# A change to a kernel

A Trainium2 kernel in raw Bass. Each change is traced through the code before it is run; then its result is given, and at the end why.

## The inputs

From the reference program:

~~~python
D_MODEL = 1024
BATCH = 1
SEQ = 512
DEPTH = 1
DEC_BATCH = 8
DEC_SEQ = 4
PAST_LEN = 4096
PAGE_SIZE = 128
MIX_WIDTH = D_MODEL
HGRN_WIDTH = MIX_WIDTH // 2
HGRN_HEADS = 4
HGRN_HEAD_DIM = HGRN_WIDTH // HGRN_HEADS
HGRN_KEY_DIM = 128
HGRN_KEY_WIDTH = HGRN_HEADS * HGRN_KEY_DIM
CONV_DIM = MIX_WIDTH - HGRN_WIDTH
CONV_GROUPS = 8
CONV_K = 3
IN_SIZES = [HGRN_KEY_WIDTH, HGRN_KEY_WIDTH, HGRN_WIDTH, HGRN_WIDTH,
            CONV_DIM, CONV_DIM, CONV_DIM]
N_IN = sum(IN_SIZES)
N_EXPERTS = 16
N_EXPERT_GROUPS = 4
EXPERTS_PER_GROUP = N_EXPERTS // N_EXPERT_GROUPS
TOP_K = 2
EXPERT_FF = 512
CHUNK = 64
ALPHA = (2 * DEPTH) ** 0.25
BETA = (8 * DEPTH) ** -0.25
LN_EPS = 1e-5
RMS_EPS = 1e-6
kernel_name = "hgrn2_shortconv_parallel_moe_decoder_step"
_drawn_inputs = setup_inputs
def setup_inputs(seed: int = 0) -> dict:
    key = jax.random.key(seed)
    ks = jax.random.split(key, 20)
    nrm = jax.random.normal
    f32 = jnp.float32
    return {
        "x_prompt": nrm(ks[0], (BATCH, SEQ, D_MODEL), f32),
        "x_sample": nrm(ks[1], (DEC_BATCH, DEC_SEQ, D_MODEL), f32),
        "state_hgrn": 0.5 * nrm(ks[2], (DEPTH, DEC_BATCH, HGRN_HEADS, HGRN_KEY_DIM, HGRN_HEAD_DIM), f32),
        "state_conv": nrm(ks[3], (DEPTH, DEC_BATCH, CONV_K - 1, CONV_DIM), f32),
        "w_in": nrm(ks[4], (DEPTH, D_MODEL, N_IN), f32) * D_MODEL ** -0.5,
        "w_out": nrm(ks[5], (DEPTH, MIX_WIDTH, D_MODEL), f32) * (MIX_WIDTH ** -0.5 * BETA),
        "lower_bounds": nrm(ks[6], (DEPTH, HGRN_KEY_WIDTH), f32),
        "hgrn_norm_g": 1.0 + 0.02 * nrm(ks[7], (DEPTH, HGRN_WIDTH), f32),
        "conv_w": nrm(ks[8], (DEPTH, CONV_K, CONV_DIM), f32) * CONV_K ** -0.5,
        "conv_norm_g": 1.0 + 0.02 * nrm(ks[9], (DEPTH, CONV_DIM), f32),
        "ln1_g": 1.0 + 0.02 * nrm(ks[10], (DEPTH, D_MODEL), f32),
        "ln1_b": 0.02 * nrm(ks[11], (DEPTH, D_MODEL), f32),
        "ln2_g": 1.0 + 0.02 * nrm(ks[12], (DEPTH, D_MODEL), f32),
        "ln2_b": 0.02 * nrm(ks[13], (DEPTH, D_MODEL), f32),
        "w_router": nrm(ks[14], (D_MODEL, N_EXPERTS), f32) * D_MODEL ** -0.5,
        "router_bias": 0.01 * nrm(ks[15], (N_EXPERTS,), f32),
        "w_gate": nrm(ks[16], (DEPTH, N_EXPERTS, D_MODEL, EXPERT_FF), f32) * D_MODEL ** -0.5,
        "w_up": nrm(ks[17], (DEPTH, N_EXPERTS, D_MODEL, EXPERT_FF), f32) * D_MODEL ** -0.5,
        "w_down": nrm(ks[18], (DEPTH, N_EXPERTS, EXPERT_FF, D_MODEL), f32) * (EXPERT_FF ** -0.5 * BETA),
    }
def setup_inputs(seed=0):
    import zlib
    import numpy as np
    out = dict(_drawn_inputs(seed))
    spreads = {}
    factors = {'ln2_g': 8.329, 'ln2_b': 7.927, 'router_bias': 3.388, 'hgrn_norm_g': 4.1}
    for name, (base, spread) in spreads.items():
        noise = np.random.default_rng([zlib.crc32(name.encode()), seed]).standard_normal(out[name].shape)
        drawn = base * np.exp(spread * noise) if base else spread * noise
        out[name] = __import__('jax').numpy.asarray(drawn.astype(out[name].dtype))
    for name, factor in factors.items():
        out[name] = (out[name] * factor).astype(out[name].dtype)
    return out
~~~

## The kernel

This version passes the check below. Parts that the changes do not touch are left out, as marked.

~~~python
from contextlib import ExitStack
import numpy as np
import concourse.bass as bass
from concourse import mybir
F32 = mybir.dt.float32
F32R = mybir.dt.float32r
U8 = mybir.dt.uint8
I32 = mybir.dt.int32
BF16 = mybir.dt.bfloat16
U32 = mybir.dt.uint32
ALU = mybir.AluOpType
ACT = mybir.ActivationFunctionType
AX = mybir.AxisListType.X
P = 128
D = 1024
KT = D // P
SEQ, DB, DS = 512, 8, 4
NS = DB * DS
T = SEQ + NS
HT = T // 2
NTT = (T + P - 1) // P
H = 4
# ... lines 23 to 28 left out
NWO = D // CW
# ... lines 30 to 33 left out
NOV = 8
NBLK = E + NOV
# ... lines 36 to 49 left out
C_ID, C_TRI, C_ONE, C_SEL, C_RST, C_SM = 0, 128, 256, 384, 416, 416 + T
C_QM = C_SM + 90
C_IO = C_QM + DB * NS
C_N = C_IO + P
SM_E16, SM_G4, SM_VAL, SM_SEQ, SM_TOK, SM_BLK = 0, 16, 20, 25, 33, 38
def constants():
# ... lines 56 to 62 left out
    t = np.arange(T)
    c[:, C_RST:C_RST + T] = np.where(t < SEQ, t % P != 0, (t - SEQ) % DS != 0)
    s = c[:, C_SM:]
    s[:, SM_E16:SM_E16 + E] = E - np.arange(E)
    s[:, SM_BLK:SM_BLK + NBLK + 1] = P * np.arange(NBLK + 1)
    s[:, SM_TOK:SM_TOK + NTT] = np.arange(NTT)[None, :] * P + p[:, None]
    c[:, C_IO:C_IO + P] = np.arange(P)[None, :]
    s[:, SM_G4:SM_G4 + TOPG] = TOPG - np.arange(TOPG)
    s[:, SM_VAL:SM_VAL + NTT] = (np.arange(NTT)[None, :] * P + p[:, None]) < T
# ... lines 72 to 79 left out
def build(nc, a):
    ctx = ExitStack()
    def sem(name):
        return ctx.enter_context(nc.semaphore(name))
    with ctx:
        x1_dram = nc.dram_tensor("x1_by_token", (T, D), F32, kind="Internal").ap()
        yg_dram = nc.dram_tensor("y_by_slot", (NBLK * P, D), F32, kind="Internal").ap()
        FW = 35472
        FA = ctx.enter_context(nc.sbuf_tensor("FA", [P, FW], F32))
# ... lines 89 to 91 left out
        ids = ctx.enter_context(nc.sbuf_tensor("ids", [P, NBLK], I32))
        slot_i = ctx.enter_context(nc.sbuf_tensor("slot_i", [P, 2 * NTT], I32))
        bank = [ctx.enter_context(nc.psum_tensor(f"bank{i}", [P, 512], F32)) for i in range(8)]
        def fa(off, n):
            return FA[:, off:off + n]
        const = fa(0, C_N)
        ident, tri = const[:, C_ID:C_ID + P], const[:, C_TRI:C_TRI + P]
        ones = const[:, C_ONE:C_ONE + P]
        groups = const[:, C_SEL:C_SEL + 32].rearrange("p (j g) -> p j g", j=4)
        reset = const[:, C_RST:C_RST + T]
        groups_t = const[0:8, C_RST:C_RST + 4 * P].rearrange("p (j c) -> p j c", j=4)
        small = const[:, C_SM:C_SM + 90]
# ... lines 104 to 111 left out
        raw += [fa(68 * K, 2048), fa(68 * K + 2 * H * T, 2048)]
        s0 = fa(32 * K, 4096).rearrange("p (b h v) -> p b h v", b=DB, h=H)
        A0 = 48 * K
        xn = fa(A0, NTT * D).rearrange("p (t n) -> p t n", t=NTT)
# ... lines 116 to 118 left out
        heads = lambda off: fa(off, H * T).rearrange("p (h t) -> p h t", h=H)
        q, k, b = heads(Q0), heads(Q0 + H * T), heads(Q0 + 2 * H * T)
        Z0 = Q0 + 3 * H * T
        z = heads(Z0)
        yc = heads(Z0)
        E0 = Z0 + H * T
        ex = [heads(E0), heads(E0 + H * T)]
        AT0 = E0 + 2 * H * T
        att = fa(AT0, H * NC * P).rearrange("p (h c t) -> p h c t", h=H, c=NC)
        att_s = fa(AT0 + H * NC * P, H * NS).rearrange("p (h t) -> p h t", h=H)
        U0 = AT0 + H * NC * P + H * NS
# ... lines 130 to 135 left out
        k_tok = fa(E0 + H * T, H * NC * P).rearrange("p (h c k) -> p h c k", h=H, c=NC)
        state = fa(E0, NC * H * P).rearrange("p (c h v) -> p c h v", c=NC, h=H)
        k_tok_s = fa(Q0 + H * T, 512).rearrange("p (h k) -> p h k", h=H)
        v_msk = fa(Q0 + H * T + 512, DB * P).rearrange("p (b v) -> p b v", b=DB)
        h_gain = fa(Q0 + H * T + 1536, 512)
        B0 = Q0 + 2 * H * T
# ... lines 142 to 144 left out
        r_conv = fa(B0 + 1024, T)[0:8, :]
        xr = fa(E0, NTT * D).rearrange("p (t n) -> p t n", t=NTT)
        ln = fa(Q0, 4 * D).rearrange("p (i n) -> p i n", i=4)
        x1T = [fa(U0, 2 * D).rearrange("p (k t) -> p k t", k=KT),
               fa(B0, 2 * D).rearrange("p (k t) -> p k t", k=KT),
# ... lines 150 to 153 left out
        off_blk = fa(B0 + 1024, 2 * NTT * NBLK).rearrange("p (s b) -> p s b", s=2 * NTT)
        in_blk = half(B0 + 1536, 2 * 2 * NTT * NBLK).rearrange("p (s i b) -> p s i b", s=2 * NTT, i=2)
        H0 = Z0 + 1024 + KT * NS
        tri_h, ones_h, iota_h, choice = half(H0, P), half(H0 + 64, P), half(H0 + 128, P), half(H0 + 192, NTT * E + E)
        row = half(H0 + 256, 2 * NTT)
# ... lines 159 to 164 stand in the diff
            fa(28 * K, NTT * D).rearrange("p (t n) -> p t n", t=NTT)
        split = [[RA[:, (8 * (2 * s + w)) * K:(8 * (2 * s + w) + 8) * K] for w in range(2)] for s in range(3)]
        xT = [RA[:, 32 * K + w * KT * T:32 * K + (w + 1) * KT * T].rearrange("p (k t) -> p k t", k=KT)
              for w in range(2)]
        xgT = [[RA[:, (48 + 8 * par + 4 * w) * K:(52 + 8 * par + 4 * w) * K].rearrange("p (k t) -> p k t", k=KT)
# ... lines 170 to 196 left out
                                                       sem("o_transposed"), sem("o_hi"), sem("o_lo"))
        s_xr, s_lnp, s_lnp2, s_wr = sem("residual_in"), sem("ln1_params_in"), sem("ln2_params_in"), sem("router_in")
        s_xr0 = sem("residual_zeroed")
        s_w, s_wc = sem("mix_out"), sem("mix_added")
        s_var, s_std, s_xgn, s_x1 = sem("ln_var"), sem("ln_std"), sem("ln_scaled"), sem("ln_out")
# ... lines 202 to 207 stand in the diff
        m_xg = [sem(f"moe_x_in{i}") for i in range(2)]
        m_t, m_th, m_tl = sem("moe_x_transposed"), sem("moe_xT_hi"), sem("moe_xT_lo")
        m_hi, m_lo, m_use = sem("moe_hi"), sem("moe_lo"), sem("moe_chunk_used")
        m_sg, m_h, m_ht, m_hh, m_hl = sem("moe_silu"), sem("moe_h"), sem("moe_h_transposed"), sem("moe_hT_hi"), sem("moe_hT_lo")
        m_ya, m_yd = sem("moe_y_act"), sem("moe_y_dve")
# ... lines 213 to 250 left out
        def tok(tt):
            return slice(tt * P, min((tt + 1) * P, T))
# ... lines 253 to 279 left out
        def gate_count(bi):
            return 2 if isinstance(bi, int) and bi == 0 else 6 * bi + 0
        def up_count(bi):
            return 4 if isinstance(bi, int) and bi == 0 else 6 * bi + 4
        def down_count(bi):
            if isinstance(bi, int) and bi == E - 1:
# ... lines 286 to 289 left out
        def count_of(bi, j):
            if isinstance(bi, int) and bi == 0:
                return {0: 1, 1: 2, 4: 3, 5: 4}[j]
            if isinstance(bi, int) and bi == E:
                return 6 * E - 2 + j - 1
            return 6 * bi + j - 1
        def slot_free_count(bi, j):
            if isinstance(bi, int) and bi == 0:
                return 1 if j == 5 else None
            if isinstance(bi, int) and bi == 1 and j < 3:
                return 2 + j
            if isinstance(bi, int) and bi == E:
# ... lines 302 to 305 left out
        def used_count(bi, j):
            if isinstance(bi, int) and bi == 0:
                return {0: 1, 1: 2, 4: 3, 5: 4}[j]
            if isinstance(bi, int) and bi == E:
                return 6 * E - 2 + j - 1
            return 6 * bi + j - 1
        def split_slot(bi, j):
            if isinstance(bi, int) and bi == 0:
                return {0: 2, 1: 0, 4: 1, 5: 2}[j]
            if isinstance(bi, int) and bi == E:
# ... lines 316 to 318 left out
        def _(sp):
            sp.dma_start(const[:, C_ID:C_ID + P], a["const_f32"][:, C_ID:C_ID + P]).then_inc(s_id, 16)
# ... lines 321 to 339 left out
            sp.dma_start(const[:, C_TRI:C_N], a["const_f32"][:, C_TRI:C_N]).then_inc(s_const, 16)
# ... lines 341 to 356 left out
            sp.dma_start(h_gain, a["hgrn_norm_g"].broadcast_to([P, 512])).then_inc(s_hg, 16)
# ... lines 358 to 362 left out
            sp.dma_start(xr[:, 0:4, :], a["x_prompt"][0].rearrange("(t p) n -> p t n", p=P)).then_inc(s_xr, 16)
            sp.dma_start(xr[0:NS, 4, :], a["x_sample"].rearrange("b t n -> (b t) n")).then_inc(s_xr, 16)
            for i, name in enumerate(("ln1_g", "ln1_b")):
                sp.dma_start(ln[:, i, :], a[name].broadcast_to([P, D])).then_inc(s_lnp, 16)
            sp.wait_ge(s_cl, 4)
            sp.dma_start(wr, a["w_router"].rearrange("(k p) e -> p k e", p=P)).then_inc(s_wr, 16)
            sp.dma_start(rt[:, 448:464], a["router_bias"].unsqueeze(0).broadcast_to([P, E])).then_inc(s_wr, 16)
            sp.wait_ge(s_s0n, 2 * H)
            sp.dma_start(a["out_hgrn_sample"][0].rearrange("b h k v -> k b h v"), s0).then_inc(s_sto, 16)
            for i, name in ((2, "ln2_g"), (3, "ln2_b")):
                sp.dma_start(ln[:, i, :], a[name].broadcast_to([P, D])).then_inc(s_lnp2, 16)
            w_gu = [a["w_gate"][0], a["w_up"][0]]
            def gu_src(which, e, c):
                w = w_gu[which][e] if isinstance(e, int) else w_gu[which][bass.ds(e, 1)].squeeze(0)
                return w[c * 512:(c + 1) * 512, :].rearrange("(p t) n -> p (t n)", t=4)
            def d_src(e, c):
                w = a["w_down"][0][e] if isinstance(e, int) else a["w_down"][0][bass.ds(e, 1)].squeeze(0)
# ... lines 380 to 398 left out
            load(2, source(4, 0, None))
            sp.wait_ge(s_on, NTT)
            for tt in range(NTT):
                sp.wait_ge(s_x1, tt + 1)
                rows = P if tt < 4 else NS
                sp.dma_start(x1_dram[tt * P:tt * P + rows, :], xr[0:rows, tt, :]).then_inc(s_x1s, 16)
# ... lines 405 to 411 stand in the diff
                for s in range(3, 3 + RING):
                    moe_loads(RING * i + s, s)
            moe_loads(E - 1, E - 1)
            moe_loads(E, E, (2, 3))
            sp.wait_ge(s_slot, 3)
            n_over = sp.value_load(itab[0:1, 0:1], min_val=0, max_val=NOV)
# ... lines 418 to 426 left out
            for tt in range(NTT):
# ... lines 428 to 431 left out
                if tt < 4:
                    sp.dma_start(a["out_prompt"][0, tt * P:(tt + 1) * P, :], xr[:, tt, :]).then_inc(s_out, 16)
                else:
                    sp.dma_start(a["out_sample"].rearrange("b t n -> (b t) n"), xr[0:NS, tt, :]).then_inc(s_out, 16)
# ... lines 436 to 440 left out
        def _(pool):
            nc.gpsimd.memset(fa(32 * K, D), 0.0).then_inc(s_zero, 1)
            pool.wait_ge(s_zero, 1)
            pool.wait_ge(s_xl, 2 * NTT)
            fill_src = fa(32 * K, D).unsqueeze(1).broadcast_to([P, NOV, D])
            pool.wait_ge(s_lo, 2)
            pool.dma_start(yg_dram[E * P:NBLK * P, :].rearrange("(b p) n -> p b n", p=P), fill_src).then_inc(s_fill, 16)
            def exponents(l):
                L, n = 1 << l, T if l < SLEVELS else SEQ
# ... lines 450 to 453 left out
                mb = mid.broadcast_to(list(bl.shape))
# ... lines 455 to 460 left out
            for (c0, c1, w) in ((0, SEQ, P), (SEQ, T, DS)):
                bv = b[:, :, c0:c1].rearrange("p h (c t) -> p h c t", t=w)
                dv = ex[0][:, :, c0:c1].rearrange("p h (c t) -> p h c t", t=w)
                last = nc.gpsimd.tensor_tensor(dv, bv[:, :, :, w - 1:w].broadcast_to(list(bv.shape)), bv, ALU.subtract)
# ... lines 465 to 467 left out
            seq_cols = const[:, C_QM:C_QM + DB * NS].rearrange("p (b t) -> p b t", b=DB)
            for h in range(H):
                last = nc.gpsimd.tensor_tensor(q_msk[:, h], q[:, h, SEQ:T].unsqueeze(1).broadcast_to([P, DB, NS]), seq_cols, ALU.mult)
            last.then_inc(s_qm, 1)
            pool.wait_ge(s_hg, 16)
            for o in (NCH - 2, NCH - 1):
                half = slice((o % 2) * CW, (o % 2) * CW + CW)
                pool.wait_ge(s_eva, act_tiles.index(tiles_of(o)[-1]) + 1)
                nc.gpsimd.tensor_tensor(sg[:, 0:4, half], sg[:, 0:4, half],
                                        h_gain[:, half].unsqueeze(1).broadcast_to([P, 4, CW]), ALU.mult)
                nc.gpsimd.tensor_tensor(sg[0:NS, 4, half], sg[0:NS, 4, half], h_gain[0:NS, half], ALU.mult).then_inc(s_sg, 1)
            seq_mask = small[0:NS, SM_SEQ:SM_SEQ + DB].unsqueeze(2).broadcast_to([NS, DB, P])
            def mask_values(h):
                nc.gpsimd.tensor_tensor(v_msk[0:NS], v_tok[0:NS, 4, h * P:(h + 1) * P].unsqueeze(1).broadcast_to([NS, DB, P]),
# ... lines 482 to 485 left out
            nc.gpsimd.memset(xr[:, 4, :], 0.0).then_inc(s_xr0, 1)
            for h in range(1, H):
                pool.wait_ge(s_sus, 2 * h)
                mask_values(h)
            def gather(bi, par):
                pool.indirect_dma_start(
                    out=xg[par], out_offset=None, in_=x1_dram,
# ... lines 493 to 501 stand in the diff
                pool.wait_ge(m_ya, bi + 1)
                pool.wait_ge(m_yd, bi + 1)
                pool.dma_start(y_slot[bi], ysb[par]).then_inc(m_st[par], 16)
            def step(bi, par):
                pool.wait_ge(m_t, bi)
                if bi < E - 1:
                    gather(bi + 1, 1 - par)
# ... lines 509 to 517 left out
            with pool.If(0 < n_over):
                for v in range(NOV):
                    with pool.If(v < n_over):
                        pool.wait_ge(m_t, E + v)
                        gather(E + v, v % 2)
# ... lines 523 to 530 left out
            for tt in range(NTT - 1):
                pool.wait_ge(s_fs, tt + 1)
                nc.gpsimd.tensor_tensor(xr[:, tt, :], xr[:, tt, :], ln[:, 3, :], ALU.add).then_inc(s_yp, 1)
# ... lines 534 to 536 left out
        def _(act):
            chain = [0]
            def link(ins):
                chain[0] += 1
                ins.then_inc(s_ac, 1)
                act.wait_ge(s_ac, chain[0])
# ... lines 543 to 561 left out
            def evacuate(o):
                for n in tiles_of(o):
# ... lines 564 to 575 left out
                    cols = [(pb[:, 0:HT], slice(0, HT)), (ps[:, 0:HT], slice(HT, T))]
# ... lines 577 to 590 left out
            for o in range(NCH + 1):
# ... lines 592 to 602 left out
                if 0 <= l < LEVELS:
                    act.wait_ge(s_d, l + 1)
                    n = T if l < SLEVELS else SEQ
                    nc.scalar.activation(ex[l % 2][:, :, 0:n], ex[l % 2][:, :, 0:n], ACT.Exp).then_inc(s_e, 1)
                if o == 9:
                    act.wait_ge(s_selt, 1)
                    act.wait_ge(s_b, H)
                    nc.scalar.activation(const[0:8, C_RST:C_RST + 4 * P], bank[7][0:8, :], ACT.Copy).then_inc(s_sel, 1)
# ... lines 611 to 687 left out
            def x_hi(bi, par):
                for c in range(2):
                    act.wait_ge(m_t, bi + 1)
# ... lines 691 to 696 left out
            def silu(bi):
                act.wait_ge(m_use, gate_count(bi))
                if not (isinstance(bi, int) and bi == 0):
# ... lines 700 to 762 left out
            for tt in range(NTT):
# ... lines 764 to 767 left out
                if tt < NTT - 1:
                    act.wait_ge(s_fr, tt + 1)
                    nc.scalar.activation(xr[:, tt, :], xr[:, tt, :], ACT.Copy, scale=rt[:, tt:tt + 1]).then_inc(s_fs, 1)
        @block.vector
        def _(dve):
            tt_, ts_, stt = nc.vector.tensor_tensor, nc.vector.tensor_scalar, nc.vector.scalar_tensor_tensor
            chain = [0]
            def link(ins):
                chain[0] += 1
                ins.then_inc(s_dv, 1)
                dve.wait_ge(s_dv, chain[0])
# ... lines 779 to 798 left out
            def evacuate(o):
                for n in tiles_of(o):
# ... lines 801 to 827 left out
                    else:
                        tt_(yc[:, h, 0:HT], yc[:, h, 0:HT], pb[:, 0:HT], ALU.mult)
                        tt_(yc[:, h, HT:T], yc[:, h, HT:T], ps[:, 0:HT], ALU.mult).then_inc(s_evd, 1)
# ... lines 831 to 838 left out
            def take_pairs(li):
                for h in range(H):
# ... lines 841 to 843 left out
                    if li == 0:
                        tt_(att[:, h, :, :], src, ident.unsqueeze(1).broadcast_to([P, NC, P]), ALU.mult).then_inc(s_pc, 1)
# ... lines 846 to 848 left out
                if li <= SLEVELS:
                    src = bank[7][0:NS, 0:H * NS].rearrange("p (h t) -> p h t", h=H)
                    if li == 0:
                        tt_(att_s[0:NS], src, ident[0:NS, 0:NS].unsqueeze(1).broadcast_to([NS, H, NS]), ALU.mult).then_inc(s_ps, 1)
                    else:
                        m = masks[0:NS, (li - 1) * P:(li - 1) * P + NS].unsqueeze(1).broadcast_to([NS, H, NS])
# ... lines 855 to 857 left out
            for o_ in range(NCH + 1):
# ... lines 859 to 868 left out
                if o_ == 3:
                    dve.wait_ge(s_eva, 4)
                    stt(ex[0][:, :, :], z[:, :, :], -1.0, z[:, :, :], ALU.mult, ALU.max).then_inc(s_abs, 1)
                if o_ == 4:
                    dve.wait_ge(s_lnf, 1)
                    link(stt(z[:, :, :], z[:, :, :], 0.0, ex[0][:, :, :], ALU.min, ALU.subtract))
                    for h in range(H):
                        nc.vector.tensor_tensor_scan(b[:, h, :], reset, z[:, h, :], 0.0, ALU.mult, ALU.add).then_inc(s_b, 1)
# ... lines 877 to 881 left out
                if o_ == NCH - 1:
# ... lines 883 to 885 left out
                    link(nc.vector.tensor_copy(s0_decay.rearrange("p (b h) -> p h b", h=H), ex[1][:, :, SEQ + DS - 1:T:DS]))
# ... lines 887 to 895 left out
            for m in range(8):
                j, cols = m // 2, slice((m % 2) * HT, (m % 2 + 1) * HT)
                dve.wait_ge(s_cbc, m + 1)
                stt(yc[:, j, cols], yc[:, j, cols], params[:, 16 + j:17 + j], bank[6 + m % 2][:, 0:HT], ALU.mult,
                    ALU.mult).then_inc(s_cf, 1)
            for c in range(NC):
# ... lines 902 to 905 left out
                else:
                    dve.wait_ge(s_st, c)
                    for h in range(H):
                        last = stt(state[:, c, h, :], state[:, c - 1, h, :], p_decay[:, h, c:c + 1], pb[:, h * P:(h + 1) * P],
                                   ALU.mult, ALU.add)
# ... lines 911 to 920 left out
            for i, tt in enumerate(range(NTT)):
# ... lines 922 to 925 left out
                nc.vector.tensor_reduce(ss[0:rows, 4 * i:4 * i + 4], o_sq[i % 2][0:rows, :].rearrange("p (h v) -> p h v", h=H),
                                        AX, ALU.add).then_inc(s_red, 1)
# ... lines 928 to 936 left out
                tt_(p3, p3, rr.unsqueeze(2).broadcast_to([rows, H, P]), ALU.mult).then_inc(s_on, 1)
# ... lines 938 to 940 left out
            def ln_gain(tt):
                dve.wait_ge(s_var, tt + 1)
                stt(xr[:, tt, :], xr[:, tt, :], mv1[:, tt, 0:1], ln[:, 0, :], ALU.subtract, ALU.mult).then_inc(s_xgn, 1)
            def ln_out(tt):
# ... lines 945 to 947 left out
                stt(xr[:, tt, :], xr[:, tt, :], rt[:, tt:tt + 1], ln[:, 1, :], ALU.mult, ALU.add).then_inc(s_x1, 1)
            def add_mix(half, tt):
# ... lines 950 to 953 left out
                dst = xr[0:rows, tt, cols]
                stt(dst, dst, ALPHA, w_bank(half, tt)[0:rows, :], ALU.mult, ALU.add).then_inc(s_wc, 1)
                dve.wait_ge(s_wc, n)
                nc.vector.bn_stats(stats[:, tt, 6 * half:6 * half + 6], xr[:, tt, cols]).then_inc(s_dv, 1)
                chain[0] += 1
            def new_states(h):
                for g in range(2):
                    dve.wait_ge(s_sus, 2 * h + g + 1)
                    for i in range(4):
                        bi = 4 * g + i
                        last = stt(s0[:, bi, h, :], s0[:, bi, h, :], s0_decay[:, bi * H + h:bi * H + h + 1],
                                   bank[1 + g][:, i * P:(i + 1) * P], ALU.mult, ALU.add)
# ... lines 966 to 969 left out
            nc.vector.tensor_copy(iota_h, const[:, C_IO:C_IO + P])
# ... lines 971 to 985 left out
            bias_b = rt[:, 448:464].unsqueeze(1).broadcast_to([P, NTT, E])
# ... lines 987 to 993 left out
            slot_f, tf, blk = rb(584, 2 * NTT), rb(600, 16), rb(616, 2 * NTT)
            bc = lambda v, n: v.unsqueeze(2).broadcast_to([P, v.shape[1], n])
# ... lines 996 to 1001 left out
            tt_(t3(r_l)[:, 0:4], bank[6][:, 0:4 * E].rearrange("p (t e) -> p t e", e=E), bias_b[:, 0:4], ALU.add)
            link(tt_(r_l[0:NS, 4 * E:NE], bank[6][0:NS, 4 * E:NE], rt[0:NS, 448:464], ALU.add))
# ... lines 1004 to 1007 left out
            tt_(pv[:, :, 0:2], p4[:, :, 0:2], p4[:, :, 2:4], ALU.add)
            tt_(pv[:, :, 2:4], p4[:, :, 0:4:2], p4[:, :, 1:4:2], ALU.add)
            tt_(pv[:, :, 4:5], p4[:, :, 0:1], p4[:, :, 3:4], ALU.add)
            link(tt_(pv[:, :, 5:6], p4[:, :, 1:2], p4[:, :, 2:3], ALU.add))
# ... lines 1012 to 1014 left out
            def first_max(out, vals, mxv, order, n):
                link(tt_(out, vals, bc(mxv, n), ALU.is_equal))
                link(tt_(out, out, order.unsqueeze(1).broadcast_to([P, NTT, n]), ALU.mult))
                link(nc.vector.tensor_reduce(tf[:, 0:NTT], out, AX, ALU.max))
                link(tt_(out, out, bc(tf[:, 0:NTT], n), ALU.is_equal))
            first_max(g3(g1), g3(gs), gm, small[:, SM_G4:SM_G4 + TOPG], TOPG)
            gmask = g1.unsqueeze(2).broadcast_to([P, NTT * TOPG, TOPG])
# ... lines 1022 to 1025 left out
            link(stt(pm, r_o1, -4.0, pm, ALU.mult, ALU.add))
            link(nc.vector.tensor_reduce(m2, t3(pm), AX, ALU.max))
            first_max(t3(r_o2), t3(pm), m2, eo, E)
            tt_(choice[:, 0:4 * E], r_o1[:, 0:4 * E], r_o2[:, 0:4 * E], ALU.add)
            tt_(choice[0:NS, 4 * E:NE], r_o1[0:NS, 4 * E:NE], r_o2[0:NS, 4 * E:NE], ALU.add).then_inc(s_oh, 1)
            link(tt_(tf[:, 8:8 + NTT], m1, m2, ALU.add))
# ... lines 1032 to 1036 left out
            full = small[:, SM_BLK + 1:SM_BLK + NTT].unsqueeze(1).broadcast_to([P, E, 4])
            link(tt_(more, cnt.unsqueeze(2).broadcast_to([P, E, 4]), full, ALU.is_gt))
            link(nc.vector.tensor_reduce(nb[:, 1:1 + E], more, AX, ALU.add))
            link(nc.vector.tensor_tensor_scan(before, ones[:, 0:E], nb[:, 0:E], 0.0, ALU.mult, ALU.add))
            tt_(t3(base), in_tile.rearrange("p (t e) -> p t e", t=NTT),
                small[:, SM_BLK:SM_BLK + E].unsqueeze(1).broadcast_to([P, NTT, E]), ALU.add)
            link(stt(tmp, before, -1.0, eo, ALU.add, ALU.add))
            link(stt(t3(over), in_tile.rearrange("p (t e) -> p t e", t=NTT), float(P),
                     tmp.unsqueeze(1).broadcast_to([P, NTT, E]), ALU.is_ge, ALU.mult))
            link(stt(rank, over, float(P), base, ALU.mult, ALU.add))
# ... lines 1047 to 1052 stand in the diff
            link(nc.vector.tensor_copy(row, ids[:, 0:n_sl]))
            link(tt_(blk, slot_f, row, ALU.subtract))
            first_slot = small[:, SM_BLK:SM_BLK + NBLK].unsqueeze(1).broadcast_to([P, n_sl, NBLK])
            link(tt_(off_blk, blk.unsqueeze(2).broadcast_to([P, n_sl, NBLK]), first_slot, ALU.subtract))
            tile_ids = small[:, SM_BLK:SM_BLK + NTT].unsqueeze(2).broadcast_to([P, NTT, NBLK])
            for n in range(2):
                sl = slice(n * NTT, (n + 1) * NTT)
                ts_(in_blk[:, sl, 0, :], off_blk[:, sl], 0.0, small[:, SM_TOK:SM_TOK + 1], ALU.is_equal, ALU.mult)
# ... lines 1061 to 1068 stand in the diff
                for v in range(NOV):
                    link(ts_(tmp, before, float(v), None, ALU.is_le))
                    link(nc.vector.tensor_reduce(tf[:, 1 + v:2 + v], tmp, AX, ALU.add))
                link(ts_(tf[:, 1:1 + NOV], tf[:, 1:1 + NOV], float(E - 1), None, ALU.min))
                nc.vector.tensor_copy(itab[:, 0:1 + NOV], tf[:, 0:1 + NOV]).then_inc(s_slot, 3)
                dve.wait_ge(s_slot, 3)
# ... lines 1075 to 1083 left out
            def x_lo(bi, par):
                for c in range(2):
                    dve.wait_ge(m_th, 2 * bi + c + 1)
                    tt_(xgT[par][1][:, 4 * c:4 * c + 4, :], bank[c][:, :].rearrange("p (k t) -> p k t", k=4),
                        f(xgT[par][0][:, 4 * c:4 * c + 4, :]), ALU.subtract).then_inc(m_tl, 1)
# ... lines 1089 to 1092 left out
            def y_half(bi, par):
                dve.wait_ge(m_use, down_count(bi))
                if not (isinstance(bi, int) and bi < 2):
                    dve.wait_ge(m_st[par], store_count(bi, par))
                nc.vector.tensor_copy(ysb[par][:, 512:D], bank[6][:, :]).then_inc(m_yd, 1)
            def hidden(bi):
                dve.wait_ge(m_use, up_count(bi))
                dve.wait_ge(m_sg, bi + 1)
                if not (isinstance(bi, int) and bi == 0):
                    dve.wait_ge(m_ht, bi)
                tt_(hbuf, silu_g, bank[3][:, :], ALU.mult).then_inc(m_h, 1)
            def step(bi, par, s=None, i=0):
                first, last = isinstance(bi, int) and bi == 0, isinstance(bi, int) and bi == E - 1
# ... lines 1106 to 1121 left out
                if first:
                    hidden(bi)
                if not last:
                    mlo(bi + 1, 1, after, i)
                if not first:
                    hidden(bi)
# ... lines 1128 to 1133 stand in the diff
            step(1, 1)
            step(2, 0)
            with dve.Fori(0, (E - 4) // RING) as i:
                for s in range(3, 3 + RING):
                    step(RING * i + s, s % 2, s, i)
            step(E - 1, 1)
# ... lines 1140 to 1144 left out
            with dve.If(0 < n_over):
                with dve.Fori(0, NOV // RING) as i:
                    for r in range(RING):
                        v, par = RING * i + r, r % 2
                        with dve.If(v < n_over):
# ... lines 1150 to 1162 left out
                            nc.vector.tensor_copy(ysb[par][:, 512:D], bank[6][:, :]).then_inc(m_yd, 1)
# ... lines 1164 to 1170 left out
            for tt in range(NTT):
                rows = P if tt < 4 else NS
                sums = [bank[i][0:rows, :] for i in sum_banks(tt)]
                out = xr[0:rows, tt, :]
# ... lines 1175 to 1181 left out
                for g in range(2):
                    last = stt(out[:, 512 * g:512 * g + 512], sums[g], mv1[0:rows, tt, 0:1],
# ... lines 1184 to 1189 left out
            stt(out, out, rt[0:rows, tt:tt + 1], ln[0:rows, 3, :], ALU.mult, ALU.add).then_inc(s_y1, 1)
        @block.tensor
        def _(pe):
            mm, tr = nc.tensor.matmul, nc.tensor.transpose
# ... lines 1194 to 1208 left out
            def project_first():
# ... lines 1210 to 1212 left out
                for hf in range(2):
                    if hf:
                        pe.wait_ge(s_lo, 1)
                    for n in range(2):
# ... lines 1217 to 1219 left out
                        for kt in range(4 * hf, 4 * hf + 4):
                            for i, (w_, x_) in enumerate(((wh, 0), (wh, 1), (wl, 0))):
                                first, end = kt == 0 and i == 0, kt == KT - 1 and i == 2
                                lhs = w_[:, kt, n * P:(n + 1) * P]
                                mm(pb[:, 0:HT], lhs, xT[x_][:, kt, 0:HT], start=first, stop=end)
                                last = mm(ps[:, 0:HT], lhs, xT[x_][:, kt, HT:T], start=first, stop=end)
# ... lines 1226 to 1229 left out
            def project(o):
                pe.wait_ge(s_lo, o + 1)
                wh, wl = chunk_weights(o % 2, 0), chunk_weights(o % 2, 1)
                for n in tiles_of(o):
# ... lines 1234 to 1237 left out
                    if kind in TOKEN_MAJOR:
                        rows = P if j < 4 else NS
                        for kt in range(KT):
                            for i, (x_, w_) in enumerate(((0, wh), (0, wl), (1, wh))):
                                last = mm(pb[0:rows, 0:CW], xT[x_][:, kt, tok(j)], w_[:, kt, :],
                                          start=(kt == 0 and i == 0), stop=(kt == KT - 1 and i == 2))
                    else:
                        for kt in range(KT):
                            for i, (w_, x_) in enumerate(((wh, 0), (wh, 1), (wl, 0))):
                                first, end = kt == 0 and i == 0, kt == KT - 1 and i == 2
                                lhs = w_[:, kt, j * P:(j + 1) * P]
                                mm(pb[:, 0:HT], lhs, xT[x_][:, kt, 0:HT], start=first, stop=end)
                                last = mm(ps[:, 0:HT], lhs, xT[x_][:, kt, HT:T], start=first, stop=end)
# ... lines 1251 to 1254 left out
            def spread(m):
# ... lines 1256 to 1259 left out
                mm(bank[6 + m % 2][:, 0:HT], groups_t[:, m // 2, :], r_conv[:, (m % 2) * HT:(m % 2 + 1) * HT],
                   start=True, stop=True).then_inc(s_cbc, 1)
            def pairs(li):
# ... lines 1263 to 1268 left out
                if li <= SLEVELS:
                    if li:
                        pe.wait_ge(s_ps, li)
                    for h in range(H):
                        last = mm(bank[7][0:NS, h * NS:(h + 1) * NS], lf[:, h, SEQ:T], rf[:, h, SEQ:T], start=True, stop=True)
                for h in range(H):
# ... lines 1275 to 1277 left out
                    for c in range(NC):
                        cols = slice(c * P, (c + 1) * P)
                        last = mm(bank[4 + p % 3][:, cols], lf[:, h, cols], rf[:, h, cols], start=True, stop=True)
                    last.then_inc(s_p, 1)
            for o_ in range(NCH):
# ... lines 1283 to 1300 left out
                if o_ == 12:
                    pe.wait_ge(s_kx, 1)
                    for m in range(H + 1):
# ... lines 1304 to 1308 left out
                        else:
                            for h in range(H):
                                last = tr(bank[4][0:NS, h * P:(h + 1) * P], k[:, h, SEQ:T], ident)
# ... lines 1312 to 1315 left out
                    for g in range(2):
                        for j in range(4):
                            last = mm(bank[6 + g][0:8, 0:HT], groups[:, j, :], sq[:, j, g * HT:(g + 1) * HT],
# ... lines 1319 to 1323 left out
            def update(c):
                if c >= 2:
                    pe.wait_ge(s_st, c - 1)
                for h in range(H):
                    last = mm(bank[4 + c % 2][:, h * P:(h + 1) * P], k_tok[:, h, c, :], v_tok[:, c, h * P:(h + 1) * P],
                              start=True, stop=True)
                last.then_inc(s_su, 1)
            def prompt_o(c):
# ... lines 1332 to 1334 left out
                for h in range(H):
                    vh = slice(h * P, (h + 1) * P)
                    last = mm(bank[c][:, vh], att[:, h, c, :], v_tok[:, c, vh], start=True, stop=(c == 0))
                    if c:
                        last = mm(bank[c][:, vh], q[:, h, cols], state[:, c - 1, h, :], start=False, stop=True)
# ... lines 1340 to 1358 left out
            for h in range(H):
                vh = slice(h * P, (h + 1) * P)
                mm(bank[6][0:NS, vh], att_s[0:NS, h, :], v_tok[0:NS, 4, vh], start=True, stop=False)
                for bi in range(DB):
                    last = mm(bank[6][0:NS, vh], q_msk[:, h, bi, :], s0[:, bi, h, :], start=False, stop=(bi == DB - 1))
# ... lines 1364 to 1367 left out
            def mix(half, conv, tt):
# ... lines 1369 to 1372 left out
                for kt in range(4):
                    for i, (x_, w_) in enumerate(((0, wh), (0, wl), (1, wh))):
                        last = mm(w_bank(half, tt)[0:rows, :], xT[x_][:, k0 + kt, tok(tt)], w_[:, kt, :],
                                  start=(conv and kt == 0 and i == 0), stop=(not conv and kt == 3 and i == 2))
                last.then_inc(s_w, 1)
            def sample_updates(h):
                pe.wait_ge(s_vm, h + 1)
                for g in range(2):
                    if h:
                        pe.wait_ge(s_s0n, 2 * h + g - 1)
                    mm(bank[1 + g][:, :], k_tok_s[0:NS, h, :], v_msk[0:NS, 4 * g:4 * g + 4, :],
# ... lines 1384 to 1400 left out
            def logits(tt):
                rows, c0 = P if tt < 4 else NS, (tt % 2) * P
                pe.wait_ge(s_1c, 2 * tt + 2)
                for kt in range(KT):
                    last = mm(bank[6][0:rows, tt * E:(tt + 1) * E], x1T[tt // 2][:, kt, c0:c0 + rows], wr[:, kt, :],
                              start=(kt == 0), stop=(kt == KT - 1))
                return last
            def turn_x1(tt):
                pe.wait_ge(s_x1, tt + 1)
                rows = P if tt < 4 else NS
                for hf in range(2):
# ... lines 1412 to 1414 left out
                    for j in range(4):
                        kt = 4 * hf + j
                        last = tr(x1t_bank(m)[:, j * rows:(j + 1) * rows], xr[0:rows, tt, kt * P:(kt + 1) * P],
# ... lines 1418 to 1440 left out
            def keep_clock(n):
                idle = RA[:, 32 * K + KT * T:32 * K + KT * T + 640]
                for _ in range(n):
                    mm(bank[0][:, :], idle[:, 512:640], idle[:, 0:512], start=True, stop=True)
            keep_clock(16)
            pe.wait_ge(s_oh, 1)
            mm(bank[4][:, 0:NE + E], tri_h, choice, start=True, stop=False)
            for j in range(1, NTT + 1):
# ... lines 1449 to 1454 stand in the diff
                    rows, i = P if tt < 4 else NS, n * NTT + tt
                    for w in range(2):
                        last = mm(bank[5][:, 0:NBLK], row_hot[0:rows, i, :], in_blk[0:rows, i, w, :],
# ... lines 1458 to 1466 stand in the diff
                last.then_inc(m_t, 1)
            def gate_up(out, par, slot, c, wait):
                pe.wait_ge(m_lo, wait)
                w = [split[slot][i].rearrange("p (t n) -> p t n", t=4) for i in range(2)]
                for t in range(4):
                    kt = 4 * c + t
                    for i, (x_, w_) in enumerate(((0, 0), (0, 1), (1, 0))):
                        last = mm(out[:, :], xgT[par][x_][:, kt, :], w[w_][:, t, :],
                                  start=(kt == 0 and i == 0), stop=(kt == KT - 1 and i == 2))
                last.then_inc(m_use, 1)
            def down(slot, c, wait):
                pe.wait_ge(m_lo, wait)
                w = [split[slot][i].rearrange("p (t n) -> p t n", t=2) for i in range(2)]
                for t in range(2):
                    kt = 2 * c + t
                    for i, (x_, w_) in enumerate(((0, 0), (0, 1), (1, 0))):
                        for g in range(2):
                            last = mm(bank[5 + g][:, :], hT[x_][:, kt, :], w[w_][:, t, 512 * g:512 * g + 512],
                                      start=(kt == 0 and i == 0), stop=(kt == 3 and i == 2))
                last.then_inc(m_use, 1)
            def h_turn(bi):
                pe.wait_ge(m_h, bi + 1)
                if not (isinstance(bi, int) and bi == 0):
# ... lines 1490 to 1494 left out
            def down_ready(bi):
                pe.wait_ge(m_hl, bi + 1)
                if not (isinstance(bi, int) and bi == 0):
                    pe.wait_ge(m_ya, bi)
                    pe.wait_ge(m_yd, bi)
            def step(bi, par):
                first, last = isinstance(bi, int) and bi == 0, isinstance(bi, int) and bi == E - 1
                pe.wait_ge(m_tl, 2 * bi + 2)
# ... lines 1503 to 1508 left out
                if not first:
                    down_ready(bi - 1)
                    down(2, 0, count_of(bi, 2))
                    down(0, 1, count_of(bi, 3))
                if not last:
# ... lines 1514 to 1521 stand in the diff
            with pe.Fori(0, (E - 4) // 2) as i:
                step(2 * i + 3, 1)
                step(2 * i + 4, 0)
            step(E - 1, 1)
            h_turn(E - 1)
# ... lines 1527 to 1531 left out
            with pe.If(0 < n_over):
                with pe.Fori(0, NOV // 2) as i:
                    for par in range(2):
                        v = 2 * i + par
                        with pe.If(v < n_over):
                            base = 6 * E + 6 * v
                            x_turn(E + v, par)
                            pe.wait_ge(m_tl, 2 * (E + v) + 2)
# ... lines 1540 to 1550 left out
            def weigh(tt, d, src, first, last):
                rows = P if tt < 4 else NS
                for g, i in enumerate(sum_banks(tt)):
                    ins = mm(bank[i][0:rows, :], diag[0:rows, d, 0:rows], src[0:rows, tt, 512 * g:512 * g + 512],
# ... lines 1555 to 1557 left out
            for tt in range(3):
                weigh(tt, 0, xr, True, False)
            pe.wait_ge(m_ya, E)
            pe.wait_ge(m_yd, E)
            weigh(3, 0, xr, True, False)
            pe.wait_ge(s_diag, 1 + 2 * NTT)
            for tt in range(NTT):
                if tt == 4:
                    pe.wait_ge(s_fg, 1)
                    weigh(4, 0, xr, True, False)
# ... lines 1568 to 1573 left out
_OUTS = [("out_prompt", (1, SEQ, D)), ("out_sample", (DB, DS, D)), ("out_hgrn_prompt", (1, 1, H, P, P)),
# ... lines 1575 to 1589 left out
~~~

## The check

Each version is built for the chip and then run in the instruction-level simulator with its race detector on. The run must end, and the outputs must be finite and agree with the reference within bounds. A version can fail by a data race, a semaphore race, a deadlock, NaN or inf, wrong values, a read of memory that it has not written, or a refusal by the build. The simulator fills memory that was never written with NaN and refuses most reads of bytes that still belong to an earlier tile.

## Change 1, to the kernel above

~~~diff
--- before.py
+++ after.py
@@ -159,6 +159,7 @@
         xg = [fa(56 * K, D), fa(60 * K, D)]
         wr = fa(Z0, KT * E).rearrange("p (k e) -> p k e", k=KT)
         silu_g, hbuf = fa(64 * K, 512), fa(66 * K, 512)
+        one_hot = [fa(AT0 + NTT * D - 2 * H * T + i * NTT * P, NTT * P).rearrange("p (t r) -> p t r", t=NTT) for i in range(2)]
         ysb = [fa(U0, D), fa(U0 + D, D)]
         diag = fa(Z0, (1 + 2 * NTT) * P).rearrange("p (i r) -> p i r", i=1 + 2 * NTT)
         y_a, y_b = fa(8 * K, NTT * D).rearrange("p (t n) -> p t n", t=NTT), \
@@ -202,6 +203,7 @@
         s_1t, s_1c, s_lg = sem("x1_transposed"), sem("x1T_copied"), sem("logits_token_major")
         s_rl, s_re = sem("logit_shifted"), sem("logit_exp")
         s_oh, s_rk, s_slot = sem("choice"), sem("rank"), sem("slots")
+        s_m0 = sem("rows_of_expert0")
         s_hot, s_tab, s_ids, s_x1s = sem("slot_indicators"), sem("token_table"), sem("token_ids"), sem("x1_stored")
         s_dv, s_ac = sem("dve_chain"), sem("act_chain")
         m_raw = [sem(f"moe_raw_in{i}") for i in range(NRAW)]
@@ -405,7 +407,7 @@
             load(6, source(2, 1, 0))
             moe_loads(1, 1, (4, 5))
             moe_loads(2, 2, (0,))
-            sp.wait_ge(m_t, 1)
+            sp.wait_ge(s_ids, 1)
             load(7, source(3, 1, 0))
             moe_loads(2, 2, range(1, 6))
             with sp.Fori(0, (E - 4) // RING) as i:
@@ -493,9 +495,7 @@
                     in_offset=bass.IndirectOffsetOnAxis(ap=ids[:, bi:bi + 1].bitcast(U32), axis=0)).then_inc(m_xg[par], 16)
             pool.wait_ge(s_x1s, 16 * NTT)
             pool.wait_ge(s_ids, 1)
-            gather(0, 0)
             gather(1, 1)
-            pool.wait_ge(m_t, 1)
             gather(2, 0)
             y_slot = yg_dram.rearrange("(b p) n -> b p n", p=P)
             def store(bi, par):
@@ -1047,6 +1047,12 @@
             both = rt[:, 88 + 2 * NE:88 + 4 * NE].rearrange("p (n x) -> p n x", n=2)
             link(tt_(prod.rearrange("p (n x) -> p n x", n=2), both, rank.unsqueeze(1).broadcast_to([P, 2, NE]), ALU.mult))
             link(nc.vector.tensor_reduce(slot_f, prod.rearrange("p (s e) -> p s e", e=E), AX, ALU.add))
+            rows0 = const[:, C_IO:C_IO + P]
+            link(tt_(one_hot[0], rows0.unsqueeze(1).broadcast_to([P, NTT, P]),
+                     slot_f[:, 0:NTT].unsqueeze(2).broadcast_to([P, NTT, P]), ALU.is_equal))
+            for tt in range(NTT):
+                stt(one_hot[1][:, tt, :], rows0, slot_f[:, NTT + tt:NTT + tt + 1], one_hot[0][:, tt, :],
+                    ALU.is_equal, ALU.add).then_inc(s_m0, 1)
             n_sl = 2 * NTT
             link(nc.vector.tensor_copy(slot_i[:, :], slot_f))
             link(ts_(ids[:, 0:n_sl], slot_i[:, :], P - 1, None, ALU.bitwise_and))
@@ -1061,8 +1067,6 @@
                 stt(in_blk[:, sl, 1, :], off_blk[:, sl], 0.0, tile_ids, ALU.is_equal, ALU.mult)
                 tt_(row_hot[:, sl], iota_h.unsqueeze(1).broadcast_to([P, NTT, P]),
                     row[:, sl].unsqueeze(2).broadcast_to([P, NTT, P]), ALU.is_equal).then_inc(s_hot, 1)
-            dve.wait_ge(s_tab, 1)
-            nc.vector.tensor_copy(ids[:, :], bank[5][:, 0:NBLK]).then_inc(s_ids, 1)
             def overflow_table():
                 link(tt_(before, before, nb[:, 1:1 + E], ALU.add))
                 link(nc.vector.tensor_copy(tf[:, 0:1], before[:, E - 1:E]))
@@ -1128,6 +1132,8 @@
             first_lo(0)
             first_lo(1)
             first_lo(2)
+            dve.wait_ge(s_tab, 1)
+            nc.vector.tensor_copy(ids[:, :], bank[5][:, 0:NBLK]).then_inc(s_ids, 1)
             overflow_table()
             x_lo(0, 0)
             step(0, 0)
@@ -1449,6 +1455,15 @@
                 last = mm(bank[4][:, j * E:NE + E], ones_h, choice[:, 0:NE + E - j * E], start=False, stop=(j == NTT))
             last.then_inc(s_rk, 1)
             keep_clock(12)
+            pe.wait_ge(s_m0, NTT)
+            pe.wait_ge(s_x1, NTT)
+            for c in range(2):
+                for t in range(4):
+                    for tt in range(NTT):
+                        rows = P if tt < 4 else NS
+                        last = mm(bank[c][:, t * P:(t + 1) * P], xr[0:rows, tt, c * 512 + t:(c + 1) * 512:4],
+                                  one_hot[1][0:rows, tt, :], start=(tt == 0), stop=(tt == NTT - 1))
+            last.then_inc(m_t, 1)
             for n in range(2):
                 pe.wait_ge(s_hot, n + 1)
                 for tt in range(NTT):
@@ -1458,9 +1473,8 @@
                                   start=(i == 0 and w == 0), stop=(i == 2 * NTT - 1 and w == 1))
             last.then_inc(s_tab, 1)
             def x_turn(bi, par):
-                pe.wait_ge(m_xg[par], 8 * (bi - par) + 16)
-                if not (isinstance(bi, int) and bi == 0):
-                    pe.wait_ge(m_tl, 2 * bi)
+                pe.wait_ge(m_xg[par], 8 * (bi - par) + 16 * par)
+                pe.wait_ge(m_tl, 2 * bi)
                 for c in range(2):
                     for t in range(4):
                         last = tr(bank[c][:, t * P:(t + 1) * P], xg[par][:, c * 512 + t:(c + 1) * 512:4], ident)
@@ -1514,8 +1528,6 @@
                     x_turn(bi + 1, 1 - par)
                 gate_up(bank[3], par, split_slot(bi, 4), 0, count_of(bi, 4))
                 gate_up(bank[3], par, split_slot(bi, 5), 1, count_of(bi, 5))
-            keep_clock(28)
-            x_turn(0, 0)
             step(0, 0)
             step(1, 1)
             step(2, 0)
~~~

### Trace

1. The hunks, in order.
- Layout: adds `one_hot[0..1]`, two F32 buffers of `NTT * P` = 640 words each.
- Semaphores: adds `s_m0`.
- SP: `wait_ge(m_t, 1)` before `load(7, ...)` becomes `wait_ge(s_ids, 1)`.
- Pool: drops `gather(0, 0)` and the wait on `m_t` before `gather(2, 0)`.
- DVE: builds `one_hot` from `slot_f` and `rows0`, with five increments of `s_m0`.
- DVE: the `s_tab` wait and the `ids` copy out of bank 5 move behind `first_lo(0..2)`.
- PE: 40 matmuls of `xr` by `one_hot[1]` into banks 0 and 1, then `m_t` += 1, ahead of the table matmuls.
- PE: `x_turn` gets new wait formulas; `keep_clock(28)` and `x_turn(0, 0)` go.

2. Where does `one_hot` lie? `xn` starts at 48K with 5120 words and `raw` goes on at 68K, which fits K = 256. With Q0 = 68K = 17408 (its line is left out, but B0 = Q0 + 2HT matches the raw slot at 68K + 2HT), HT_ = H*T = 2176, Z0 = 23936, E0 = 26112, AT0 = 30464, U0 = 32640. `xr` occupies 26112..31232. `one_hot[0]` is 31232..31872 and `one_hot[1]` is 31872..32512, below `att_s` and U0. The old owner is the tail of `att` (30464..32512), read by PE in `prompt_o`. DVE writes only after the router's rank result, whose matmuls come later on PE, and matmuls complete in program order. The layouts of `row_hot` and a few others are left out, so overlap with those cannot be examined.

3. Are the values right? `slot_f[:, 0:NTT]` is the first choice's slot and `slot_f[:, NTT:]` the second's. Block 0 is slots 0..127 and `rows0` is `np.arange(P)`. `C_IO` = 1306, while the overwrite `C_RST:C_RST + 4 * P` ends at 896, so the iota is intact. `stt(..., ALU.is_equal, ALU.add)` computes (rows0 == second slot) + first indicator. A token's two experts differ, so the sum is 0 or 1. The scalar is an fp32 `[P, 1]` column and all inputs are in SBUF at partition 0, which is legal. `slot_f` and `one_hot[0]` are each produced under `link`, so the same-engine reads are fenced by a semaphore.

4. Does the matmul give the transpose? With lhsT = `xr[0:rows, tt, c*512+t:(c+1)*512:4]` (128 features) and rhs = `one_hot[1][0:rows, tt, :]`, out[f, r] = sum over tokens x[tok, f] * hot[tok, r]. The former `tr(bank[c][:, t*P:...], xg[par][:, c*512+t:...:4])` put the same feature order in the same columns. Tile 4 uses 32 rows, so its padding rows are not read. Unused slots used to hold the row their table id named; now they hold 0, which stays finite through silu and down.

5. PSUM groups: within bank c the group for t opens at tt = 0 and ends at tt = 4 before t+1 opens. A later `start` clears bits over the bank, not data, and the finished 128 columns are not added to again. Size is 4 * 128 = 512 fp32, one bank.

6. Are banks 0 and 1 free? `keep_clock(12)` already writes bank 0 just before. Bank 1 was last read by `new_states` on DVE or by the x1 copies. `logits` waits for `s_1c` up to 10. The call of `new_states` is left out; its reads precede the router if it is called where defined, and `wait_ge(s_m0, NTT)` then covers them. `s_m0` gets exactly five increments, and the wait is for 5. `wait_ge(s_x1, NTT)` covers `xr`.

7. `m_t` = 1 now comes before the tables. What may start early? ACT `x_hi(0, 0)` writes `xgT[0][0]` at RA 12288..13312. `keep_clock` reads `idle` at 32K + KT*T = 12544..13184, which overlaps. Would that race? The remaining calls, 16 and 12, are ahead of the incrementing matmul on PE, and matmuls end in order; the call of 28, which would have raced, is removed. Pool's `wait_ge(m_t, bi)` is discussed in step 9.

8. SP's `load(7)` targets the raw slot at 68K + 2HT = 21760 = B0, if slot 7 is the last appended, and `in_blk` is at B0 + 1536. PE reads `in_blk` until `s_tab`. With the old wait this would now be open, but `s_ids` is raised by the DVE copy that follows `wait_ge(s_tab, 1)`, so both PE's reads and DVE's writes are behind it.

9. Gathers. `m_xg[1]` receives experts 1, 3, ...; `m_xg[0]` receives 2, 4, .... The wait is 8*(bi-par)+16*par: bi=1 → 16, bi=2 → 16, bi=3 → 32, bi=4 → 32, bi=15 → 128 (eight odd gathers), E=16 → 128 (2..16, eight), 17 → 144 (nine). Every value is the full count. `gather(2, 0)` is now the first writer of `xg[0]`, so no earlier reader needs `m_t`. `gather(3, 1)` in `step(2)` waits for `m_t` ≥ 2, which means `x_turn(1)` has finished with `xg[1]`. `m_tl` ≥ 2*bi for bi = 1 is 2, raised by `x_lo(0, 0)`.

10. Deadlock through the moved copy? `s_ids` now needs `first_lo(0..2)`. Those are chunks 0..2, in split slots 2, 0, 1; chunk 3 is the first that needs `m_use` (`slot_free_count(0, 5)` = 1). SP, before its `s_ids` wait, issues `moe_loads(1, 1, (4, 5))` and `moe_loads(2, 2, (0,))`, the eleventh chunk; with eight raw slots that needs only three split chunks, precisely what `first_lo(0..2)` delivers. ACT may stop at `x_hi(0)` for `m_t`, but that depends on `s_m0`, raised earlier on DVE, not on `s_ids`. PE's `s_hot` waits are also met before `first_lo`. No cycle shows; ACT's exact order is left out.

11. Bank 5: `ids` is copied before `x_lo(0, 0)` on DVE, and PE's `step(0, 0)` begins with `wait_ge(m_tl, 2)`. The first `down` into bank 5 is in `step(1)`, so it comes after the copy. `ids` as scratch is consumed by the linked copy into `row`. Pool reads `ids` only after `s_ids`.

12. Weighing: counts, shapes and feature order agree. The riskiest access is `load(7)` over `in_blk`, closed by `sp.wait_ge(s_ids, 1)`; next is `x_hi(0)` over `idle`, closed by removing `keep_clock(28)`. The remaining doubt is a left-out buffer at 31232..32512. The forecast is a pass.

Verdict before the run: it passes the check (chance of passing: 84 in 100).

### Result

The version passed the check. It also gave the right result on a Trainium2 chip.

## Why change 1 passed

A near version failed with a data race:

~~~text
RaceCondition: Single-core race (core 0)
WRITE(FA) without proper synchronization with prior op READ(FA) which is PE instruction #2168, but this WRITE is only synchronized with PE instructions through #2167. The current op is SDMA packets on HWDGE queue of SP (qSPDynamicHW) engines 0,1,2,3,4,5,6,7,8,9,10,11,12,13,14,15 (#64 on engine 0).
Prior Instruction I-5456 :  PE Matmult wait:S[slot_indicators]>=1 out=[dt.float32@bank5_set:[[512, 128], [1, 24]]] in=[dt.bfloat16@FA_set+46592:[[70944, 128], [1, 24]], dt.bfloat16@FA_set+43520:[[70944, 128], [1, 128]]] start_tensor_calc=True stop_tensor_calc=False tile_size=(128, 128) tile_position=(0, 0) 
[cut]
~~~

From that version to this one:

~~~diff
--- before.py
+++ after.py
@@ -408,5 +408,5 @@
             moe_loads(1, 1, (4, 5))
             moe_loads(2, 2, (0,))
-            sp.wait_ge(m_t, 1)
+            sp.wait_ge(s_ids, 1)
             load(7, source(3, 1, 0))
             moe_loads(2, 2, range(1, 6))
~~~

The riskiest place is SP's `load(7, source(3, 1, 0))`. Its raw slot, `fa(68 * K + 2 * H * T, 2048)`, is words 21760 to 23808 of `FA` and starts at B0. PE's table matmuls read two operands there. The message gives them as bf16 offsets 43520 and 46592, which are words 21760 (the 128 columns of `row_hot`) and 23296 (the 24 columns of `in_blk`, `half(B0 + 1536, ...)`).

In the kernel before the change, `m_t` first rose in `x_turn(0, 0)`. That call waited for a gather, which waited for `s_ids`, so `wait_ge(m_t, 1)` also covered the table reads. The change raises `m_t` on the `one_hot` matmuls, directly ahead of the table.

The near version kept `sp.wait_ge(m_t, 1)`. Its DMA write was ordered only through PE #2167, while #2168, the matmul with `wait:S[slot_indicators]>=1`, still read `FA`.

`sp.wait_ge(s_ids, 1)` closes this. DVE raises `s_ids` only after `dve.wait_ge(s_tab, 1)`, and `s_tab` sits on the last table matmul. PE matmuls complete in program order, as the Trainium skill's TensorE page states. The deciding rule, that a semaphore raised by a PE matmul covers that matmul and PE's earlier ones but not later ones, comes from the message and this code.

The trace in hindsight. The forecast was right. Step 8 decided it: it placed `load(7)` at 21760, found that the old wait would be open, and followed `s_ids` back to `s_tab`. It named only `in_blk`; the message shows `row_hot` in the same slot.

Step 3 has one false number: "ends at 896". `C_RST` is 416, so `C_RST:C_RST + 4 * P` ends at 928. The iota at 1306 is still untouched.

Step 6 rested on the unseen call of `new_states`, step 10 on the unseen bodies of `load` and `moe_loads` and on ACT's order, and step 2 on buffers not printed. The pass finds no race or deadlock there in the simulator, and the chip run gave the right result.

To carry over. When a semaphore increment moves to an earlier instruction, list every wait on it in all engines and check which later reads each wait used to cover, above all for DMA loads that reuse the bytes.
